# A change to a kernel

A Trainium2 kernel in raw Bass. Each change is traced through the code before it is run; then its result is given, and at the end why.

## The inputs

From the reference program:

~~~python
D_MODEL = 1024
BATCH = 1
SEQ = 256
DEPTH = 1
HEAD_DIM = 64
NSA_HEADS = 8
NSA_KV_HEADS = 2
NSA_GROUP = NSA_HEADS // NSA_KV_HEADS
SB_HEADS = 8
CMP_BLOCK = 32
CMP_STRIDE = 16
CMP_HIDDEN = HEAD_DIM
SEL_BLOCK = 64
SEL_TOPK = 16
WINDOW = 512
NSA_QBLOCK = 64
SB_QBLOCK = 128
N_BUCKETS = 32
MAX_DISTANCE = 128
D_FF = 4 * D_MODEL
EPS = 1e-6
FORCED_BONUS = 1e4
NEG_BLOCK = -1e9
NEG_LOGIT = -1e30
Q_A_W = NSA_HEADS * HEAD_DIM
KV_A_W = NSA_KV_HEADS * HEAD_DIM
GATE_A_W = NSA_HEADS * 3
SB_W = SB_HEADS * HEAD_DIM
IN_SPLITS = (Q_A_W, KV_A_W, KV_A_W, KV_A_W, KV_A_W, KV_A_W, KV_A_W, GATE_A_W, SB_W, SB_W, SB_W, D_MODEL, D_MODEL)
IN_WIDTH = Q_A_W + 6 * KV_A_W + GATE_A_W + 3 * SB_W + 2 * D_MODEL
MEM_LEN = 256
CHUNK = 128
SG_GROUPS = 8
SG_GROUP_DIM = 64
SG_WIDTH = SG_GROUPS * SG_GROUP_DIM
MLA_HEADS = 8
MLA_NOPE = 64
MLA_ROPE = 32
MLA_V = 64
MLA_QK = MLA_NOPE + MLA_ROPE
MLA_Q_RANK = 384
MLA_KV_RANK = 256
MLA_WIDTH = MLA_HEADS * MLA_V
MEM_HEADS = 4
COL_U = 0
def setup_inputs(seed=0):
    out = dict(first_inputs(seed))
    for name, value in second_inputs(seed + 1).items():
        if name != "x":
            out[name + "_2"] = value
    return out
def setup_inputs(seed=0):
    import zlib
    import numpy as np
    out = dict(_drawn_inputs(seed))
    spreads = {}
    factors = {'rel_bias': 3.27,
     'norm1_g': 8.0,
     'norm2_g': 5.325,
     'cmp_k_w1': 3.374,
     'cmp_k_w2': 3.211,
     'q_norm_g': 8.0,
     'k_norm_g': 8.0,
     'ffn1_norm_2': 2.901,
     'mix_norm_2': 2.846,
     'b_gate_2': 21.573,
     'sg_ln_g_2': 39.058,
     'sg_ln_b_2': 64.0,
     'mla_cq_norm_2': 8.0,
     'mla_ckv_norm_2': 8.0,
     'mla_q_norm_2': 8.0,
     'mla_k_norm_2': 8.0,
     'mem_norm_2': 8.0,
     'mem_q_norm_2': 8.0,
     'mem_k_norm_2': 8.0,
     'ffn2_norm_2': 10.623,
     'sg_b_2': 6.536}
    for name, (base, spread) in spreads.items():
        noise = np.random.default_rng([zlib.crc32(name.encode()), seed]).standard_normal(out[name].shape)
        drawn = base * np.exp(spread * noise) if base else spread * noise
        out[name] = __import__('jax').numpy.asarray(drawn.astype(out[name].dtype))
    for name, factor in factors.items():
        out[name] = (out[name] * factor).astype(out[name].dtype)
    return out
~~~

## The kernel

This version passes the check below. Parts that the changes do not touch are left out, as marked.

~~~python
from contextlib import ExitStack
import numpy as np
import concourse.bass as bass
from concourse import mybir
F32 = mybir.dt.float32
F32R = mybir.dt.float32r
I32 = mybir.dt.int32
ACT = mybir.ActivationFunctionType
ALU = mybir.AluOpType
AX = mybir.AxisListType
P = 128
T = 256
TT = T // P
D = 1024
KD = D // P
HD = 64
DFF, DFF2 = 4096, 2816
KF, KF2 = DFF // P, DFF2 // P
NEG = -1e30
EPS = 1e-6
N_CMP = 15
# ... lines 22 to 24 left out
SLOT = 8
RAW_GATES = 4
MIX_BANKS = (3, 3, 4, 4, 5, 6)
W1_WIDE = 9
MIX_EARLY = len(MIX_BANKS)
C_BEFORE = ((0, 1, 2), (3, 4), (5, 6), (7,))
SPATIAL_AT = {2: (0,), 3: (1,), 4: (2,), 5: (3,), 6: (4,), 7: (5,), 8: (6, 7)}
SQ = 3
RING = 6
# ... lines 34 to 42 stand in the diff
BEFORE_FIRST = {"x_ss": 0, "bias": 1}
FIRST_SLOTS = 16
BIG = 12582912.0
TWO_PI = 6.283185307179586
# ... lines 47 to 53 left out
def span(first, n=P):
    return list(range(first, first + n))
# ... lines 56 to 62 left out
def stream_chunks():
    out = []
    def stationary(name, cols, rows):
        for r in rows:
            out.append((name, r, cols))
# ... lines 68 to 71 left out
    full = [span(k * P) for k in range(KD)]
    half = [span(k * P) for k in range(4)]
    for k in range(KD):
        for c in (C_VS, C_VW, *(C_VB + j * P for j in range(4)), C_KC, C_VC):
            out.append(("w_in", span(k * P), span(c)))
        for c in (C_KB, C_QB):
            for b in range(4):
                out.append(("w_in", span(k * P), span(c + b * P)))
    stationary("w_in", span(C_GA), full)
    for c in (C_KS, C_KW):
        stationary("w_in", span(c), full)
    for b in range(4):
        stationary("w_in", span(b * HD, HD) + span((4 + b) * HD, HD), full)
    for name in ("cmp_k_w1", "cmp_v_w1"):
        for j in range(CMP_CHUNKS):
            out.append((name, j, None))
    for c in (C_MA, C_MB):
        for b in range(KD):
            stationary("w_in", span(c + b * P), full)
# ... lines 91 to 100 stand in the diff
    moving("mem_w_kv_2", 512, 512, KD)
    for m in range(KF):
        stationary("mlp_w1", span(m * P), full)
    for m in range(KD):
        stationary("mlp_w2", span(m * P), [span(k * P) for k in range(KF)])
    def swiglu(gu, down):
        for m in range(KF2):
            stationary(gu, span(m * P), full)
            stationary(gu, span(DFF2 + m * P), full)
        for m in range(KD):
            stationary(down, span(m * P), [span(k * P) for k in range(KF2)])
# ... lines 112 to 198 left out
def plan_psum():
    where, used = {}, [0] * 8
    for name, b in [*BEFORE_FIRST.items(), *FIRST_BANKS.items()]:
        where[name] = (b, used[b])
# ... lines 203 to 215 left out
    for m, b in enumerate(MIX_BANKS):
        where[f"mix2_{m}"] = (b, used[b])
        used[b] += 1
    return where
def proj_names():
    out = ["ga", "ks", "kw", "qa0", "qa2", "qa3"]
    out += ["cmp_hid_k", "cmp_hid_v", "ma0", "cmp_turn_k", "cmp_turn_v"]
# ... lines 223 to 230 stand in the diff
    out += [f"w2_{m}" for m in range(KD)]
    def swiglu(p):
        return [f"{p}{w}{m}" for m in range(KF2) for w in "gu"] + [f"{p}d{m}" for m in range(KD)]
    out += swiglu("f1")
# ... lines 235 to 243 left out
def attn_names():
    out = [f"ss_{n}" for n in ("ks", "kw", "qa0", "qa1", "qa2", "qa3")]
    out += ["sbz0", "sbz1", "sbz2", "sbz3", "ss_cmp", "sbz4", "sbz5"]
    return out
def selection_names():
# ... lines 249 to 255 stand in the diff
        out += [f"mem_k{b}", f"ss_mem_k{b}"]
    out += ["mem_v0", "mem_v1"]
    out += ["ss_cq", "ss_ckv"] + [f"ss_qm{b}" for b in range(3)] + ["sv0", "sv1", "ss_qm3"]
    out += [f"ss_uq{h}" for h in range(8)]
# ... lines 260 to 274 left out
ROW_X, ROW_MEM, ROW_1, ROW_2, ROW_3, ROW_4 = range(6)
def build(nc, stream, ada, c_d, x_t, mem_t, cols_d, mats_d, buckets_d, table_d, pos_d, cmp_w2_d,
          cmp_pos_d, sg_w_d, sg_b_d, sg_ln_d, out_t):
    n_slots = stream.shape[0]
    where = plan_psum()
    with ExitStack() as ctx:
# ... lines 281 to 291 left out
        def R(ap):
            return bass.AP(rounded_view[ap.tensor.name], ap.offset, ap.ap)
# ... lines 294 to 301 left out
        rounded = sb_split("rounded", [P, HALVES * SLOT * P])
# ... lines 303 to 314 left out
        hidden, hidden_lo = body[:, 0::2, :], body[:, 1::2, :]
# ... lines 316 to 327 left out
        gates, merged = wide[:, 0:24, :], wide[:, 24:32, :]
# ... lines 329 to 333 left out
        row_rinv = sb("row_rinv", [P, T])
        part = sb("part", [P, 2, T])
# ... lines 336 to 381 left out
        ada_full = [sem(f"ada_full{i}") for i in range(ADA_RING)]
        ada_early_full = [sem(f"ada_early_full{i}") for i in range(len(spare))]
        ada_summed = sem("ada_summed")
        bank_full = [sem(f"bank_full{b}") for b in range(8)]
        bank_free = [sem(f"bank_free{b}") for b in range(8)]
        loaded = {n: sem(f"loaded_{n}") for n in ("c", "x", "x_end", "mem", "mem_end", "mem_back", "cols", "mats", "bias_in", "small", "pos", "sg", "bias")}
# ... lines 388 to 397 left out
        u_normed, u_rounded, u_ready = sem("u_normed"), sem("u_rounded"), sem("u_ready")
# ... lines 399 to 403 left out
        merged_raw, merged_rounded, merged_ready = sem("merged_raw"), sem("merged_rounded"), sem("merged_ready")
        silu_ready = sem("silu_ready")
        gate_scaled, half_copied = sem("gate_scaled"), sem("half_copied")
# ... lines 407 to 413 stand in the diff
        latent_ready, k_pe_ready = sem("latent_ready"), sem("k_pe_ready")
        rope_angle_ready, rope_ready = sem("rope_angle_ready"), sem("rope_ready")
        sg_var_ready, sg_dev_ready, sg_ln_ready = sem("sg_var_ready"), sem("sg_dev_ready"), sem("sg_ln_ready")
# ... lines 417 to 421 left out
        def full(eng, name):
            b, k = where[name]
            eng.wait_ge(bank_full[b], k + 1)
        def evacuated(eng, name):
            b, k = where[name]
            eng.wait_ge(bank_free[b], k + 1)
# ... lines 428 to 437 left out
        slot_at = {"x_ss": 0, **{f"u{k}": 2 * k for k in range(KD)}}
# ... lines 439 to 444 left out
        def splitter(split):
            at = {"next": 0}
            def ahead(name, reach=HALVES):
                while at["next"] < len(split_slots) and split_slots[at["next"]] < slot_at[name] + reach:
                    split(at["next"], split_slots[at["next"]])
                    at["next"] += 1
            return ahead
        def bank(name):
            return psum[where[name][0]]
        def free(ins, name):
            ins.then_inc(bank_free[where[name][0]], 1)
# ... lines 456 to 459 left out
        def chain(eng, s):
            n = [0]
            def step(ins):
                n[0] += 1
                ins.then_inc(s, 1)
                eng.wait_ge(s, n[0])
# ... lines 466 to 474 left out
        def _(sp):
            def load(r, i):
                sp.dma_start(ring[:, r * SLOT * P:(r + 1) * SLOT * P], stream[i]).then_inc(slot_full[r], 16)
# ... lines 478 to 485 left out
            for half, name in ((slice(0, 4), "x"), (slice(4, 8), "x_end")):
                sp.dma_start(x[:, half, :], x_t[:, half, :]).then_inc(loaded[name], 16)
            sp.dma_start(c_row, c_d).then_inc(loaded["c"], 16)
            sp.dma_start(cols[:, :], cols_d).then_inc(loaded["cols"], 16)
            sp.dma_start(buckets, buckets_d).then_inc(loaded["bias_in"], 16)
            sp.dma_start(table[:, :], table_d).then_inc(loaded["bias_in"], 16)
# ... lines 492 to 495 left out
            for k in range(RING // 2, KD):
                load_ada_early(k)
                if k + 1 == KD:
                    sp.dma_start(mats[:, 1:, :], mats_d[:, 1:, :]).then_inc(loaded["mats"], 16)
                for n in (2 * k, 2 * k + 1):
                    load_again(n)
                if k == KD // 2:
                    for half, name in ((slice(0, 4), "mem"), (slice(4, 8), "mem_end")):
                        sp.dma_start(mem_n[:, half, :], mem_t[:, half, :]).then_inc(loaded[name], 16)
            for n in range(FIRST_SLOTS, 3 * RING):
                load_again(n)
            sp.dma_start(cmp_w2, cmp_w2_d).then_inc(loaded["small"], 16)
            for e, rr in enumerate((LO, HI)):
                sp.dma_start(kc_ext.rearrange("p w h t -> p (w h) t")[rr, :, T - e:T - e + 32],
                             cmp_pos_d[rr, :].unsqueeze(1).to_broadcast([HD, 4, 32])).then_inc(loaded["small"], 16)
            sp.dma_start(pos_i[:, :], pos_d).then_inc(loaded["pos"], 16)
# ... lines 512 to 524 left out
        def _(pe):
            at = {"chunk": 0, "owed": 0, "squares": 0}
            def mm(out, lhs, rhs, start=False, stop=False):
                return nc.tensor.matmul(out, lhs, rhs, start=start, stop=stop, skip_group_check=True)
            def claim(name):
                b, k = where[name]
                if k:
                    pe.wait_ge(bank_free[b], k)
                return psum[b]
            def done(ins, name):
                ins.then_inc(bank_full[where[name][0]], 1)
# ... lines 536 to 544 left out
            def take(n=1):
                c = at["chunk"]
                slot, first = c // SLOT, c % SLOT * P
                if first == 0:
                    q = nth_split[slot]
                    pe.wait_ge(slot_split_by_pool if by_pool(q) else slot_split, splits_before(q + 1, by_pool(q)))
                at["chunk"] = c + n
                return (R(slot_round(nth_split[slot])[:, first:first + n * P]),
                        R(slot_weights(slot)[:, first:first + n * P]))
            def give_back(ins, chunk):
                n = chunk // SLOT - at["owed"]
                if n > 0:
                    ins.then_inc(slot_used, n)
                    at["owed"] += n
            def project(name, k, rhs, ready=None):
                ps = claim(name)
                hi, lo = rhs
                for i in range(k):
                    chunk = at["chunk"]
                    w_hi, w_lo = take()
                    if ready:
                        ready(i)
                    give_back(mm(ps[:, 0:T], w_hi, R(hi[:, i, :]), i == 0), chunk)
                    mm(ps[:, 0:T], w_hi, R(lo[:, i, :]))
                    ins = mm(ps[:, 0:T], w_lo, R(hi[:, i, :]), stop=i == k - 1)
                done(ins, name)
            def project_wide(name, k, rhs, ready=None):
                ps = claim(name)
                hi, lo = rhs
                for i in range(k):
                    chunk = at["chunk"]
                    w_hi, w_lo = take()
                    if ready:
                        ready(i)
                    if i % 2 == 0:
                        give_back(mm(ps[:, 0:2 * T], w_hi, both(hi[:, i, :], lo[:, i, :]), i == 0), chunk)
                        ins = mm(ps[:, 0:T], w_lo, R(hi[:, i, :]))
                    else:
                        give_back(mm(ps[:, 0:T], w_lo, R(hi[:, i, :])), chunk)
                        ins = mm(ps[:, 0:2 * T], w_hi, both(hi[:, i, :], lo[:, i, :]), stop=i == k - 1)
                done(ins, name)
            def project_first(name, rhs, rounded, ready, before, halfway=None):
                ps = claim(name)
                hi, lo = rhs
                chunk = at["chunk"]
                w_hi, w_lo = take(KD)
                for i in range(KD):
                    c = slice(i * P, (i + 1) * P)
                    pe.wait_ge(rounded, before + i + 1)
                    ins = mm(ps[:, 0:T], w_hi[:, c], R(hi[:, i, :]), i == 0)
                    if i == 0:
                        give_back(ins, chunk)
                    mm(ps[:, 0:T], w_lo[:, c], R(hi[:, i, :]))
                if halfway:
                    halfway()
                for i in range(KD):
# ... lines 601 to 606 stand in the diff
                for i in range(k):
                    if halfway and i == k // 2:
                        halfway()
                    chunk = at["chunk"]
                    w_hi, w_lo = take(width // P)
                    if ready:
                        ready(i)
                    for t in range(TT):
                        at_t = slice(t * P, (t + 1) * P)
                        ins = mm(ps[t][:, 0:width], R(hi[:, i, at_t]), w_hi, i == 0)
# ... lines 617 to 630 left out
            def sum_gathered(name, row):
                ps = claim(name)
                pe.wait_ge(row_gathered, row - ROW_1 + 1)
                n = gathered_blocks(row)
                mm(ps[:, 0:T], mat("ones"), row_squares[:, n - 1, :], True)
                for i in range(n, KD):
                    pe.wait_ge(row_squares_ready, row * KD + i + 1)
                    ins = mm(ps[:, 0:T], mat("ones"), row_squares[:, i, :], stop=i == KD - 1)
                done(ins, name)
            def sum_row(name, row, src):
                ps = claim(name)
                for i in range(KD):
                    pe.wait_ge(row_squares_ready, row * KD + i + 1)
                    ins = mm(ps[:, 0:T], mat("ones"), src[:, i, :], i == 0, i == KD - 1)
                done(ins, name)
            u_parts, hidden_parts, mem_parts = (u, u_lo), (hidden, hidden_lo), (mem_hi, mem_lo)
            pe.wait_ge(ones_ready, 1)
            sum_row("x_ss", ROW_X, merged)
            pe.wait_ge(loaded["bias_in"], 32)
# ... lines 650 to 667 left out
            def both_done(ins, k, a, b):
                if k == KD - 1:
                    ins.then_inc(bank_full[FIRST_BANKS[a]], 2)
# ... lines 671 to 674 left out
            for k in range(KD):
                chunk = at["chunk"]
                w_hi, w_lo = take(SLOT)
                pe.wait_ge(u_ready, ROW_X * KD + k + 1)
# ... lines 679 to 688 left out
                chunk = at["chunk"]
                w_hi, w_lo = take(SLOT)
# ... lines 691 to 704 left out
            pe.wait_ge(loaded["mats"], 16)
# ... lines 706 to 709 left out
            pe.wait_ge(loaded["small"], 48)
            for w, n in enumerate("kv"):
# ... lines 712 to 716 left out
                for i in range(CMP_CHUNKS):
                    chunk = at["chunk"]
# ... lines 719 to 840 left out
            project("mb0", KD, u_parts)
            sb_values(3)
            def up_sb(m):
                project(f"up_sb{m}", 4, (attn_b, attn_b_lo1), (lambda i: evacuated(pe, f"sbo{i}")) if m == 0 else None)
            for i in range(8):
                if i:
                    project(f"mb{i}", KD, u_parts)
                if i and i % 2 == 0:
                    nsa_values(i // 2 - 1)
                if i == 7:
                    up_sb(0)
# ... lines 852 to 857 stand in the diff
                if m % 2:
# ... lines 859 to 880 stand in the diff
                for m in range(KD):
                    project_wide(f"{p}d{m}", KF2, hidden_parts, (lambda i: pe.wait_ge(hidden_ready, before + i + 1)) if m == 0 else None)
            swiglu("f1", ROW_2, KF)
            raw_parts = (raw, raw_lo)
            project_first("cq0", raw_parts, raw_rounded, raw_ready, 0, lambda: sum_gathered("x3_ss", ROW_3))
            project("cq1", KD, raw_parts)
            project("cq2", KD, raw_parts)
            project_first("ckv0", u_parts, u_rounded, u_ready, ROW_3 * KD)
            sum_squares("cq", "ones", 3)
            project("ckv1", KD, u_parts)
            project("kr", KD, u_parts)
# ... lines 892 to 902 left out
            for h in range(8):
                project(f"uq{h}", 3, (latent, latent_lo), (lambda i: pe.wait_ge(latent_ready, i + 1)) if h == 0 else None)
# ... lines 905 to 912 left out
            for b in range(RAW_GATES):
                project(f"uk{b}", 2, kv_latent, (lambda i: pe.wait_ge(latent_ready, 4 + i)) if b == 0 else None)
# ... lines 915 to 1001 left out
            def mix_step(m, k):
                chunk = at["chunk"]
                w_hi, w_lo = take()
# ... lines 1005 to 1015 left out
            for m in range(MIX_EARLY):
# ... lines 1017 to 1021 left out
                if m not in (0, 2):
                    ins.then_inc(bank_full[MIX_BANKS[m]], MIX_BANKS.count(MIX_BANKS[m]))
# ... lines 1024 to 1027 left out
        def _(pool):
            def load_ada(first, last):
                for n in range(first, last):
                    pool.wait_ge(ada_summed, ADA_EARLY + max(n - ADA_RING + 1, 0))
                    pool.dma_start(ada_ring[:, n % ADA_RING, :], ada[ADA_EARLY + n]).then_inc(ada_full[n % ADA_RING], 16)
            at = {"q": first_of_pool, "gathered": 0}
# ... lines 1034 to 1043 left out
            load_ada(0, ADA_RING)
            pool.wait_ge(bias_stored, 16)
            pool.dma_start(bias, bass.AP(bias_rows.tensor, bias_rows.offset, [[1, P], [512, 8], [1, T]])
                           ).then_inc(loaded["bias"], 16)
            load_ada(ADA_RING, ADA_RING + ADA_IN_KEYS)
            pool.wait_ge(u_rounded, (ROW_MEM + 1) * KD)
            pool.dma_start(mem_parts_kept[0], R(mem_n)).then_inc(mem_stored, 16)
            pool.wait_ge(u_ready, (ROW_MEM + 1) * KD)
            pool.dma_start(mem_parts_kept[1], R(mem_n_lo)).then_inc(mem_stored, 16)
            pool.wait_ge(bias_cmp_filled, 1)
# ... lines 1054 to 1060 stand in the diff
                    at["q"] += 1
                    if by_pool(q):
                        split_slot(q)
            def gather_squares(row, last, meanwhile=None):
                for i in range(1, gathered_blocks(row)):
                    split_slots_until(f"{last}{i}")
                    pool.wait_ge(row_squares_ready, row * KD + i + 1)
                    ins = pool.tensor_tensor(row_squares[:, i, :], row_squares[:, i - 1, :], row_squares[:, i, :], ALU.add)
                    if i < gathered_blocks(row) - 1:
                        at["gathered"] += 1
                        ins.then_inc(row_gathering, 1)
                        pool.wait_ge(row_gathering, at["gathered"])
                        if meanwhile:
                            meanwhile(i)
                ins.then_inc(row_gathered, 1)
                if meanwhile:
                    meanwhile(gathered_blocks(row) - 1)
            split_slots_until("mb0")
# ... lines 1079 to 1084 stand in the diff
            load_ada(ADA_UP, ADA_MIX)
            gather_squares(ROW_1, "mix", lambda i: load_ada(ADA_MIX + i - 1, ADA_MIX + i))
            split_slots_until("mem_v1")
            load_ada(ADA_MIX + gathered_blocks(ROW_1) - 1, 48 - ADA_EARLY)
            pool.wait_ge(ada_summed, 48)
            pool.dma_start(sg_w[:, :, :], sg_w_d).then_inc(loaded["sg"], 16)
            pool.dma_start(sg_ln[:, :, :], sg_ln_d).then_inc(loaded["sg"], 16)
            pool.memset(lines[:, :], 0.0).then_inc(lines_cleared, 1)
            pool.wait_ge(lines_cleared, 1)
            pool.dma_start(sg_b, sg_b_d).then_inc(loaded["sg"], 16)
            pool.wait_ge(loaded["sg"], 48)
# ... lines 1096 to 1101 left out
        def _(act):
            n_squares, n_rinv, n_row = [0], [0], [0]
            step = chain(act, act_step)
            a = nc.scalar.activation
            def round_slot(q, n):
                act.wait_ge(slot_full[n % RING], 16 * (n // RING + 1))
                if q >= HALVES:
                    act.wait_ge(slot_used, split_slots[q - HALVES] + 1)
                a(R(slot_round(q)), slot_weights(n), ACT.Copy).then_inc(slot_rounded, 1)
            ahead = splitter(round_slot)
            def output(name, reach=HALVES):
                ahead(name, reach)
                full(act, name)
            def taken(name):
                ahead(name)
                evacuated(act, name)
# ... lines 1118 to 1132 left out
            def row_square(dst, src, ready=None):
                for i in range(KD):
                    if ready:
                        ready(i)
                    a(dst[:, i, :], src[:, i, :], ACT.Square).then_inc(row_squares_ready, 1)
            def row_inv(name, reach=HALVES):
# ... lines 1139 to 1141 left out
                evacuated(act, name)
                a(row_rinv[:, :], log_ms[:, :], ACT.Exp, scale=-0.5).then_inc(row_rinv_ready, 1)
                act.wait_ge(row_rinv_ready, n_row[0])
            def round_row(row, hi, lo):
                for i in range(KD):
                    act.wait_ge(u_normed, (row - (row > ROW_2)) * KD + i + 1)
                    a(R(hi[:, i, :]), lo[:, i, :], ACT.Copy).then_inc(u_rounded, 1)
            def shift_row(row, shift, meanwhile=None):
                for i in range(KD):
                    if meanwhile and i in (2, 6):
                        ahead(meanwhile, i // 6)
# ... lines 1153 to 1160 stand in the diff
                src = bank(name)[:, :].rearrange("p (b s d) -> p b s d", s=2, d=HD)
                dst = dst.rearrange("p (b s) c -> p b s c", s=2)
                a(dst[:, :, 0, 0:HD], src[:, :, 0, :], ACT.Copy)
                free(a(dst[:, :, 1, HD:P], src[:, :, 1, :], ACT.Copy), name)
            nc.scalar.preload_act_table_set("exp_and_others")
            act.wait_ge(loaded["x"], 16)
            row_square(merged, x, lambda i: act.wait_ge(loaded["x_end"], 16) if i == KD // 2 else None)
            act.wait_ge(loaded["c"], 16)
            a(c_tanh, c_row, ACT.Tanh, scale=0.5).then_inc(c_tanh_ready, 1)
            nc.scalar.preload_act_table_set("natural_log_exp_and_others")
            act.wait_ge(loaded["cols"], 16)
# ... lines 1172 to 1174 left out
            for k in range(KD):
# ... lines 1176 to 1178 left out
                a(R(u[:, k, :]), u_lo[:, k, :], ACT.Identity, bias=mod[:, k:k + 1]).then_inc(u_rounded, 1)
                if k >= KD // 2:
                    for i in (2 * k - KD, 2 * k + 1 - KD):
                        act.wait_ge(loaded["mem" if i < KD // 2 else "mem_end"], 16)
# ... lines 1183 to 1186 left out
            for t in range(TT):
                src = bank(f"vsw{t}")[:, t * T:(t + 1) * T].rearrange("p (r s d) -> p r s d", r=2, d=HD)
# ... lines 1189 to 1216 left out
            act.wait_ge(loaded["mats"], 16)
# ... lines 1218 to 1233 left out
            def exps(i, parts):
# ... lines 1235 to 1240 left out
                for k, (src, dst) in parts.items():
                    ins = a(dst, src, ACT.Exp, scale=-1.0 if i < 8 else 1.0, bias=stats[:, i % 2, 0, k:k + 1], accum_out=stats[:, i % 2, 1, k:k + 1])
                ins.then_inc(weights_raw, 1)
            def nsa_exp(i):
                w = nsa_weights[i % 2]
                at = [w[:, 0:128], w[:, 128:256], w[:, 256:512], w[:, 512:768], w[:, 768:768 + N_CMP], w[:, 784:784 + N_CMP]]
                exps(i, {k: (s, s) for k, s in enumerate(at)})
            act.wait_ge(mem_stored, 32)
            sb_log(0)
# ... lines 1250 to 1264 stand in the diff
                    output("cmp_out_k")
                    a(cmp_k[:, 0, 0:N_CMP], bank("cmp_out_k")[:, 0:N_CMP], ACT.Copy)
                    free(a(cmp_k[:, 1, 0:N_CMP], bank("cmp_out_k")[:, 0:N_CMP], ACT.Square), "cmp_out_k")
                    output("cmp_out_v")
# ... lines 1269 to 1272 left out
                if h == 2:
                    output("ss_cmp")
# ... lines 1275 to 1282 left out
            for i in range(8):
# ... lines 1284 to 1287 left out
                for br, c in enumerate("sw"):
                    output(f"nsat{i}{c}")
# ... lines 1290 to 1292 left out
                if i % 2 == 0:
                    taken(f"ma{i + 1}")
                    a(gates[:, i:i + 2, :], gates[:, i:i + 2, :], ACT.Tanh, scale=0.5).then_inc(tanh_ready, 1)
            def round_merged(before, lo, first=None, then=None):
                for m in range(KD):
                    if first:
                        first(m)
                    if before == 0 or m == 0:
                        ahead(f"{'up_sb' if before == 0 else 'br_c'}{m}")
                    act.wait_ge(merged_raw, before + m + 1)
                    a(R(merged[:, m, :]), lo[:, m, :], ACT.Copy).then_inc(merged_rounded, 1)
                    if before and m < KD - 1:
                        ahead(f"br_c{m + 1}")
                    if then:
                        then(m)
            def round_hidden(i):
                a(R(hidden[:, i, :]), hidden_lo[:, i, :], ACT.Copy).then_inc(hidden_rounded, 1)
# ... lines 1310 to 1324 left out
            def copy_half(dst, name):
                output(name)
                a(dst, bank(name)[:, T:2 * T], ACT.Copy).then_inc(half_copied, 1)
# ... lines 1328 to 1338 left out
            act.wait_ge(hidden_raw, KF)
            round_hidden(KF - 1)
            def round_and_square(row, last, i, gain, after):
# ... lines 1342 to 1344 left out
                a(R(u[:, i, :]), x[:, i, :], ACT.Copy, scale=col(gain, i)).then_inc(u_rounded, 1)
# ... lines 1346 to 1354 left out
            def swiglu(p, before):
                for m in range(KF2):
                    if m == 0:
                        taken(f"{p}g0")
                    else:
                        if m >= 2:
                            act.wait_ge(hidden_raw, before + m - 1)
                        copy_half(part[:, m % 2, :], f"{p}g{m}")
                        act.wait_ge(hidden_raw, before + m)
                        round_hidden(m - 1)
# ... lines 1365 to 1371 stand in the diff
            swiglu("f1", KF)
            def round_raw(i):
                taken(f"f1d{i}")
# ... lines 1375 to 1412 left out
            for h in range(1, 8):
                square(f"uq{h}")
                inv_rms(f"uq{h - 1}", 96, lambda: taken(f"qm{h + 1}") if h < 3 else act.wait_ge(normed, h - 2))
# ... lines 1416 to 1462 left out
            for i in range(12):
                if i < 10:
                    two_gates(2 * i + RAW_GATES)
                if i < RAW_GATES:
                    taken(f"gate{i}")
                    a(gates[:, i, :], gates[:, i, :], ACT.Tanh, scale=0.5, bias=half_bias[:, i:i + 1]).then_inc(raw_gate_ready, 1)
# ... lines 1469 to 1484 left out
        def _(dve):
            v = nc.vector
            step = chain(dve, dve_step)
# ... lines 1488 to 1495 left out
            def output(name):
                ahead(name)
                full(dve, name)
            def taken(name):
                ahead(name)
                evacuated(dve, name)
# ... lines 1502 to 1517 left out
            def norm_row(hi, lo, src, gain, row, shift=None, meanwhile=None):
                dve.wait_ge(row_rinv_ready, row + 1)
# ... lines 1520 to 1524 left out
                for i in range(KD):
                    dve.wait_ge(u_rounded, row * KD + i + 1)
# ... lines 1527 to 1531 left out
                    ins.then_inc(u_ready, 1)
            def gains(name):
                return cols[:, AT[name]:AT[name] + KD]
            def ada_sum(w, j, c):
                at = j * KD + c
                v.tensor_tensor_reduce(out=w, in0=w, in1=c_row, scale=0.5, scalar=col("ada_b", at), op0=ALU.mult, op1=ALU.add,
                                       accum_out=mod[:, at:at + 1]).then_inc(ada_summed, 1)
            def ada_step():
                n = n_ada[0]
                n_ada[0] += 1
                dve.wait_ge(ada_full[n % ADA_RING], 16 * (n // ADA_RING + 1))
                ada_sum(ada_ring[:, n % ADA_RING, :], 2 + n // KD, n % KD)
                if n == KD - 1:
                    dve.wait_ge(ada_summed, ADA_EARLY + KD)
                    v.tensor_scalar(mod[:, ada_part(2)], mod[:, ada_part(2)], 0.5, None, ALU.mult).then_inc(mod_ready, 1)
                if n == 3 * KD - 1:
                    dve.wait_ge(ada_summed, ADA_EARLY + 3 * KD)
                    v.scalar_tensor_tensor(out=mod[:, ada_part(4)], in0=mod[:, ada_part(4)], scalar=1.0, in1=gains("norm2_g"),
                                           op0=ALU.add, op1=ALU.mult).then_inc(mod_ready, 1)
            v.memset(mat("ones"), 1.0).then_inc(ones_ready, 1)
            dve.wait_ge(loaded["cols"], 16)
            v.tensor_scalar(half_bias[:, :], cols[:, AT["b_gate_2"]:AT["b_gate_2"] + 24], 0.5, None, ALU.mult).then_inc(half_bias_ready, 1)
            dve.wait_ge(loaded["c"], 16)
# ... lines 1555 to 1567 left out
            def low_part_of_u(i):
                dve.wait_ge(u_rounded, ROW_X * KD + i + 1)
                v.scalar_tensor_tensor(out=R(u_lo[:, i, :]), in0=u_lo[:, i, :], scalar=mod[:, i:i + 1], in1=R(u[:, i, :]),
                                       op0=ALU.add, op1=ALU.subtract).then_inc(u_ready, 1)
# ... lines 1572 to 1611 left out
            before = mat("before")
            def softplus(h):
# ... lines 1614 to 1616 left out
                step(v.scalar_tensor_tensor(out=w[:, 2, :], in0=bank(f"sbz{h}")[:, 0:384], scalar=0.0, in1=w[:, 1, :],
                                            op0=ALU.max, op1=ALU.add))
                v.tensor_tensor(w[:, 2, 0:P], w[:, 2, 0:P], before, ALU.mult)
                v.tensor_tensor(w[:, 2, T:T + P], w[:, 2, T:T + P], before, ALU.mult).then_inc(softplus_ready, 1)
            softplus(0)
# ... lines 1622 to 1628 stand in the diff
                        for s, rr in enumerate((LO, HI)):
# ... lines 1630 to 1636 stand in the diff
                        v.tensor_copy(gate_t[:, :, 2 * t:2 * t + 2], g[:, :, 1:3])
                        v.tensor_scalar(gate_t[:, :, 4 + t], g[:, :, 0], col("sees_a_block", t), None, ALU.mult).then_inc(gate_t_ready, 1)
                if h == 2:
                    ahead("ss_cmp")
                    dve.wait_ge(cmp_rinv_ready, 1)
                    for s, rr in enumerate((LO, HI)):
# ... lines 1643 to 1686 left out
            dve.wait_ge(loaded["bias"], 16)
# ... lines 1688 to 1694 left out
            for i in range(8):
                if i < 6:
                    nsa_logits(i + 2)
                if i < 7:
# ... lines 1699 to 1704 stand in the diff
                dve.wait_ge(merged_rounded, n + 1)
                v.tensor_tensor(R(lo[:, m, :]), lo[:, m, :], R(merged[:, m, :]), ALU.subtract).then_inc(merged_ready, 1)
            def rest_of_hidden(n, i):
                dve.wait_ge(hidden_rounded, n + 1)
                v.tensor_tensor(R(hidden_lo[:, i, :]), hidden_lo[:, i, :], R(hidden[:, i, :]), ALU.subtract).then_inc(hidden_ready, 1)
            for m in range(KD):
                dve.wait_ge(tanh_ready, m // 2 + 1)
                taken(f"mb{m}")
                for n, g, dst in ((f"up_nsa{m}", m, merged_lo1[:, m, :]), (f"up_sb{m}", 8 + m, part[:, m % 2, :])):
                    output(n)
                    free(v.scalar_tensor_tensor(out=dst, in0=gates[:, g, :], scalar=1.0, in1=bank(n)[:, 0:T],
# ... lines 1716 to 1718 left out
                v.tensor_tensor(merged_lo1[:, m, :], merged_lo1[:, m, :], part[:, m % 2, :], ALU.add).then_inc(merged_raw, 1)
# ... lines 1720 to 1744 left out
            def rope_steps():
                dve.wait_ge(loaded["pos"], 16)
# ... lines 1747 to 1767 left out
            def add_half(dst, name, copies):
                dve.wait_ge(half_copied, copies)
                free(v.tensor_tensor(dst, bank(name)[:, 0:T], dst, ALU.add), name)
                evacuated(dve, name)
            steps = rope_steps()
            for m in range(KF):
                if m < KD:
                    ada_step()
                if m < W1_WIDE:
                    taken(f"w1_{m}")
                    v.tensor_tensor(hidden_lo[:, m, :], part[:, m % 2, :], part[:, m % 2, :], ALU.mult).then_inc(hidden_raw, 1)
# ... lines 1779 to 1793 left out
            def add_and_split(last, gate, gain, row, reach_later=False):
                def low_part(i):
                    dve.wait_ge(u_rounded, row * KD + i + 1)
                    v.scalar_tensor_tensor(out=R(u_lo[:, i, :]), in0=x[:, i, :], scalar=gain[:, i:i + 1], in1=R(u[:, i, :]),
                                           op0=ALU.mult, op1=ALU.subtract).then_inc(u_ready, 1)
# ... lines 1799 to 1816 left out
            def scale_raw(b):
                full(dve, f"cq{b}")
                free(v.tensor_tensor(latent[:, b, :], bank(f"cq{b}")[:, 0:T], row_rinv[:, :], ALU.mult), f"cq{b}")
# ... lines 1820 to 1822 left out
            def swiglu(p, row, before):
                dve.wait_ge(row_rinv_ready, row + 1)
                for m in range(KF2):
                    output(f"{p}g{m}")
# ... lines 1827 to 1838 stand in the diff
                for m in range(KD):
                    ahead(f"{p}d{m}")
                    for _ in range(5):
                        next(steps, None)
                    add_both(f"{p}d{m}", m, 0.5)
                    if row == ROW_2 and m:
                        raw_low_part(m - 1)
                if row == ROW_2:
                    raw_low_part(KD - 1)
            swiglu("f1", ROW_2, KF)
# ... lines 1849 to 1851 left out
            for first, n, last, sums, meanwhile in ((0, 3, "cq2", "ss_cq", "ckv1"), (3, 2, "ckv1", "ss_ckv", "qm0")):
# ... lines 1853 to 1855 left out
                for i in range(first, first + n):
                    ahead(meanwhile)
                    z, lo = latent[:, i, :], latent_lo[:, i, :]
# ... lines 1859 to 1865 left out
                    v.tensor_tensor(R(lo), lo, R(z), ALU.subtract).then_inc(latent_ready, 1)
# ... lines 1867 to 1874 left out
            v.tensor_tensor(kr[:, 1, :], kr[:, 1, :], part[:, 0, :], ALU.add).then_inc(k_pe_ready, 1)
# ... lines 1876 to 1884 left out
            def mla_q_norm(h):
                taken(f"uq{h}")
                r = take_rinv()
                v.tensor_tensor(pair_q[:, h, :], part[:, h % 2, :], r, ALU.mult).then_inc(normed, 1)
# ... lines 1889 to 1908 left out
            def sg_norm():
                ahead("su3")
                dve.wait_ge(sg_dev_ready, 1)
                dve.wait_ge(loaded["sg"], 48)
# ... lines 1913 to 1971 left out
            def add_branch(m):
                taken(f"br_b{m}")
                v.tensor_tensor(merged_lo2[:, m, :], merged_lo2[:, m, :], part[:, m % 2, :], ALU.add).then_inc(branches_added, 1)
# ... lines 1975 to 2002 left out
            for m in range(KD):
                gate_branch(part[:, m % 2, :], 2 * KD + m, f"br_c{m}", False)
                evacuated(dve, f"br_c{m}")
                v.tensor_tensor(merged_lo2[:, m, :], merged_lo2[:, m, :], part[:, m % 2, :], ALU.add).then_inc(merged_raw, 1)
# ... lines 2007 to 2013 left out
def lay_out(a):
# ... lines 2015 to 2021 left out
    src = dict(sq)
    for n in ("cmp_k_w1", "cmp_v_w1"):
        pairs = sq[n].reshape(2 * CMP_CHUNKS, P, HD)
        src[n] = np.concatenate([pairs[0::2], pairs[1::2]], axis=2)
    chunks = stream_chunks()
# ... lines 2027 to 2073 left out
~~~

## The check

Each version is built for the chip and then run in the instruction-level simulator with its race detector on. The run must end, and the outputs must be finite and agree with the reference within bounds. A version can fail by a data race, a semaphore race, a deadlock, NaN or inf, wrong values, a read of memory that it has not written, or a refusal by the build. The simulator fills memory that was never written with NaN and refuses most reads of bytes that still belong to an earlier tile. The race detector takes semaphore waits and drains, with what follows from them, as order. Queue order serves between TensorE's matmuls and transposes, except in the row-tile case below; on another engine it does not order a compute instruction's write after an earlier compute instruction's read, whatever the distance. It also counts as data races, when nothing orders them, two engines on one PSUM bank and 32-partition quadrant, reads included; two matmuls from different row tiles of one tiling mode into one bank and quadrant; and two Pool instructions in which different Q7 cores both read or both write the same 16 partitions, the cores being counted from each operand's start partition. A wait on an engine's compute instruction covers its earlier compute instructions. Most reads of SBUF or PSUM bytes last written under another tensor's name are refused, padding included.

## Change 1, to the kernel above

~~~diff
--- before.py
+++ after.py
@@ -34,9 +34,10 @@
 HALVES = 4
 ADA_RING = 3
 ADA_EARLY = 16
-ADA_SB = (2, 1, 1, 2, 1, 2, 0, 0)
-ADA_IN_KEYS, ADA_BEFORE_SB, ADA_IN_UP, ADA_IN_MIX = 2, 5, (0, 2, 4, 6), (0, 1, 2, 4, 5, 6)
-ADA_UP = ADA_BEFORE_SB + sum(ADA_SB) + ADA_RING
+ADA_SB = (0, 2, 2, 2, 1, 2, 0, 0)
+ADA_IN_KEYS, ADA_BEFORE_SB, ADA_IN_NSA, ADA_IN_UP, ADA_IN_MIX = 2, 5, (1, 3), (0, 2, 4), (0, 1, 2, 5, 6)
+ADA_NSA = ADA_BEFORE_SB + sum(ADA_SB) + ADA_RING
+ADA_UP = ADA_NSA + len(ADA_IN_NSA)
 ADA_MIX = ADA_UP + len(ADA_IN_UP)
 FIRST_BANKS = {"vsb0": 0, "vsb1": 1, "vsw0": 2, "vsw1": 2, "kc": 3, "vc": 3, "kb0": 4, "kb1": 4, "kb2": 5, "kb3": 5,
                "qb0": 6, "qb1": 6, "qb2": 7, "qb3": 7}
@@ -91,10 +92,11 @@
     for m in range(KD):
         if m == 0:
             stationary("w_up_sb", span(m * P), half)
+            stationary("mem_w_kv_2", span(m // 2 * P), full)
         stationary("w_up_nsa", span(m * P), [span(b * HD, HD) + span((4 + b) * HD, HD) for b in range(4)])
         if m:
             stationary("w_up_sb", span(m * P), half)
-        if m % 2 == 0:
+        if m and m % 2 == 0:
             stationary("mem_w_kv_2", span(m // 2 * P), full)
     for m in range(KD):
         stationary("w_out", span(m * P), full)
@@ -223,8 +225,8 @@
     out += ["ga_turn", "ma1", "cmp_out_k", "cmp_out_v", "ma2", "ma3", "ma4"]
     return out
 def later_proj_names():
-    out = ["up_sb0", "up_nsa1", "up_nsa0", "up_sb1"]
-    for m in range(2, KD):
+    out = ["up_nsa0"]
+    for m in range(1, KD):
         out += [f"up_nsa{m}", f"up_sb{m}"]
     out += [f"mix{m}" for m in range(KD)]
     out += [f"w1_{m}" for m in range(KF)]
@@ -249,7 +251,7 @@
     out = [("sbz6", 1), ("sbz7", 2), ("sbo3", 1), ("ma5", 0), ("ma6", 0), ("ma7", 0)]
     for i in range(8):
         out += [(f"nsa{i}a", 3 + i % 2 * 2), (f"nsa{i}b", 4 + i % 2 * 2), (f"mb{i}", 0), (f"nsat{i}s", 2), (f"nsat{i}w", 7)]
-    return out + [(f"nsao{b}", 1) for b in range(4)]
+    return out + [(f"nsao{b}", 1) for b in range(4)] + [("up_sb0", 6)]
 def later_attn_names():
     out = []
     for b in range(4):
@@ -407,7 +409,7 @@
         def gated_before(before):
             return 0 if before == KF else KF2 - 1
         def halves_before(before):
-            return KF - W1_WIDE + (0 if before == KF else 2 * KF2 - 1)
+            return KF - W1_WIDE + (0 if before == KF else 2 * KF2 - 2)
         mask_rounded = sem("mask_rounded")
         lines_cleared = sem("lines_cleared")
         hidden_raw, hidden_rounded, hidden_ready = sem("hidden_raw"), sem("hidden_rounded"), sem("hidden_ready")
@@ -601,6 +603,31 @@
                     pe.wait_ge(ready, before + i + 1)
                     ins = mm(ps[:, 0:T], w_hi[:, i * P:(i + 1) * P], R(lo[:, i, :]), stop=i == KD - 1)
                 done(ins, name)
+            def project_first_two(names, rhs, rounded, ready, before, halfway=None):
+                hi, lo = rhs
+                ps, weights, chunks = [claim(n) for n in names], [], []
+                for n in names:
+                    chunks.append(at["chunk"])
+                    slot_at[n] = chunks[-1] // SLOT
+                    weights.append(take(KD))
+                for part_of_k in (range(KD - 1), range(KD - 1, KD)):
+                    for t, (w_hi, w_lo) in enumerate(weights):
+                        for i in part_of_k:
+                            c = slice(i * P, (i + 1) * P)
+                            pe.wait_ge(rounded, before + i + 1)
+                            ins = mm(ps[t][:, 0:T], w_hi[:, c], R(hi[:, i, :]), i == 0)
+                            if i == 0 and t == 0:
+                                give_back(ins, chunks[0])
+                            mm(ps[t][:, 0:T], w_lo[:, c], R(hi[:, i, :]))
+                for t, (w_hi, w_lo) in enumerate(weights):
+                    if t and halfway:
+                        halfway()
+                    for i in range(KD):
+                        pe.wait_ge(ready, before + i + 1)
+                        ins = mm(ps[t][:, 0:T], w_hi[:, i * P:(i + 1) * P], R(lo[:, i, :]), stop=i == KD - 1)
+                        if i == 0 and t:
+                            give_back(ins, chunks[1])
+                    ins.then_inc(bank_full[where[names[t]][0]], 1)
             def project_tokens(names, k, lhs, width, halfway=None, ready=None):
                 ps = [claim(n) for n in names]
                 hi, lo = lhs
@@ -852,6 +879,8 @@
                 nsa_turn(i)
                 if i % 2 == 0 and i < 6:
                     nsa_scores(i // 2 + 1)
+            pe.wait_ge(loaded["mem_back"], 32)
+            project("mem_k0", KD, mem_parts)
             nsa_values(3)
             for m in range(KD):
                 project(f"up_nsa{m}", 4, (attn_a, attn_a_lo1), (lambda i: evacuated(pe, f"nsao{i}")) if m == 0 else None)
@@ -859,22 +888,19 @@
                     sum_squares(f"mem_k{m // 2}", "ones")
                 if m:
                     up_sb(m)
-                else:
-                    pe.wait_ge(loaded["mem_back"], 32)
-                if m % 2 == 0:
+                if m and m % 2 == 0:
                     project(f"mem_k{m // 2}", KD, mem_parts)
             for m in range(KD):
                 project(f"mix{m}", KD, (merged, merged_lo1), (lambda i: pe.wait_ge(merged_ready, i + 1)) if m == 0 else None)
             project_tokens(["mem_v0", "mem_v1"], KD, mem_parts, 512, lambda: sum_gathered("x1_ss", ROW_1))
-            project_first("w1_0", u_parts, u_rounded, u_ready, ROW_1 * KD)
-            for m in range(1, KF):
+            project_first_two(("w1_0", "w1_1"), u_parts, u_rounded, u_ready, ROW_1 * KD)
+            for m in range(2, KF):
                 (project_wide if m >= W1_WIDE else project)(f"w1_{m}", KD, u_parts)
             for m in range(KD):
                 project_wide(f"w2_{m}", KF, hidden_parts, (lambda i: pe.wait_ge(hidden_ready, i + 1)) if m == 0 else None)
             def swiglu(p, row, before):
-                project_first(f"{p}g0", u_parts, u_rounded, u_ready, row * KD)
-                sum_gathered(f"x{row - ROW_1 + 1}_ss", row)
-                project_wide(f"{p}u0", KD, u_parts)
+                project_first_two((f"{p}g0", f"{p}u0"), u_parts, u_rounded, u_ready, row * KD,
+                                  lambda: sum_gathered(f"x{row - ROW_1 + 1}_ss", row))
                 for m in range(1, KF2):
                     project_wide(f"{p}g{m}", KD, u_parts)
                     project_wide(f"{p}u{m}", KD, u_parts)
@@ -1054,7 +1080,8 @@
             pool.wait_ge(loaded["bias"], 16)
             for t, seen in enumerate((P // CMP_STRIDE - 1, N_CMP)):
                 pool.tensor_copy(bias_cmp[:, :, t, 0:seen], backwards(bias, (seen - 1) * CMP_STRIDE, seen, CMP_STRIDE)).then_inc(lines_ready, 1)
-            load_ada(ADA_RING + ADA_IN_KEYS, ADA_UP)
+            evacuated(pool, "cmp_hid_k")
+            load_ada(ADA_RING + ADA_IN_KEYS, ADA_NSA)
             def split_slots_until(name):
                 while at["q"] < len(split_slots) and split_slots[at["q"]] < slot_at[name] + HALVES:
                     q = at["q"]
@@ -1079,6 +1106,7 @@
             evacuated(pool, "sbz7")
             pool.wait_ge(mem_stored, 32)
             pool.dma_start(R(mem_hi), mem_parts_kept[0]).then_inc(loaded["mem_back"], 16)
+            load_ada(ADA_NSA, ADA_UP)
             split_slots_until("mb5")
             evacuated(pool, "nsa7a")
             pool.dma_start(R(mem_lo), mem_parts_kept[1]).then_inc(loaded["mem_back"], 16)
@@ -1153,8 +1181,8 @@
                     act.wait_ge(u_normed, (row - (row > ROW_2)) * KD + i + 1)
                     a(R(u[:, i, :]), u_lo[:, i, :], ACT.Identity,
                       bias=mod[:, shift * 8 + i:shift * 8 + i + 1]).then_inc(u_rounded, 1)
-            def copy(dst, name, src=None, **kw):
-                output(name)
+            def copy(dst, name, src=None, reach=HALVES, **kw):
+                output(name, reach)
                 free(a(dst, bank(name)[:, 0:T] if src is None else src, ACT.Copy, **kw), name)
             def spread_heads(dst, name):
                 output(name)
@@ -1250,15 +1278,15 @@
             for h in range(8):
                 if h == 7:
                     nc.scalar.preload_act_table_set("exp_and_others")
-                copy(gates[:, h, :], f"ma{h}")
+                copy(gates[:, h, :], f"ma{h}", reach=HALVES if h else HALVES - 1)
                 if h == 0:
                     nc.scalar.preload_act_table_set("exp_and_others")
                     for w, n in enumerate("kv"):
-                        output(f"cmp_turn_{n}")
+                        output(f"cmp_turn_{n}", HALVES - 1)
                         for s, rr in enumerate((LO, HI)):
                             ins = a(cmp_tanh[rr, w, 0:N_CMP], bank(f"cmp_turn_{n}")[rr, s * N_CMP:(s + 1) * N_CMP], ACT.Tanh, scale=0.5)
                         ins.then_inc(cmp_tanh_ready, 1)
-                    output("ga_turn")
+                    output("ga_turn", HALVES - 1)
                     free(a(gate_tanh[:, :, :], bank("ga_turn")[:, 0:48].rearrange("p (t g) -> p t g", t=TT), ACT.Tanh, scale=0.5), "ga_turn")
                     nc.scalar.preload_act_table_set("natural_log_exp_and_others")
                 if h == 1:
@@ -1365,7 +1393,10 @@
                         ahead(f"{p}u{m}")
                         act.wait_ge(gate_scaled, gated_before(before) + m)
                     a(part[:, m % 2, :], part[:, m % 2, :], ACT.Silu).then_inc(silu_ready, 1)
-                    copy_half(hidden_lo[:, m, :], f"{p}u{m}")
+                    if m:
+                        copy_half(hidden_lo[:, m, :], f"{p}u{m}")
+                    else:
+                        ahead(f"{p}u0")
                 ahead(f"{p}u{KF2 - 1}")
                 act.wait_ge(hidden_raw, before + KF2)
                 round_hidden(KF2 - 1)
@@ -1622,7 +1653,7 @@
             for h in range(8):
                 if h == 0:
                     for w, n in enumerate("kv"):
-                        ahead(f"cmp_turn_{n}")
+                        ahead(f"cmp_turn_{n}", HALVES - 1)
                         dve.wait_ge(cmp_tanh_ready, w + 1)
                         th = cmp_tanh[:, w, 0:N_CMP]
                         step(v.tensor_scalar(th, th, 0.5, 0.5, ALU.mult, ALU.add))
@@ -1630,7 +1661,7 @@
                             ins = v.tensor_tensor(cmp_turned[rr, w, 0:N_CMP], cmp_tanh[rr, w, 0:N_CMP],
                                                   bank(f"cmp_turn_{n}")[rr, s * N_CMP:(s + 1) * N_CMP], ALU.mult)
                         free(ins, f"cmp_turn_{n}")
-                    taken("ga_turn")
+                    evacuated(dve, "ga_turn")
                     step(v.tensor_scalar(gate_tanh[:, :, :], gate_tanh[:, :, :], 0.5, 0.5, ALU.mult, ALU.add))
                     for t in range(TT):
                         g = gate_tanh[:, t, :].rearrange("p (h r) -> p h r", r=3)
@@ -1699,6 +1730,8 @@
                     nsa_scale(i + 1)
                 if i and i % 2 == 0:
                     split_output(attn_a[:, i // 2 - 1, :], attn_a_lo1[:, i // 2 - 1, :], f"nsao{i // 2 - 1}")
+                if i in ADA_IN_NSA:
+                    ada_step()
                 ahead(f"nsat{i}w")
             split_output(attn_a[:, 3, :], attn_a_lo1[:, 3, :], "nsao3")
             def rest_of_merged(n, m, lo):
@@ -1827,12 +1860,16 @@
                     if m == 0:
                         free(v.tensor_tensor(part[:, 0, :], bank(f"{p}g0")[:, 0:T], row_rinv[:, :], ALU.mult), f"{p}g0")
                     else:
-                        add_half(part[:, m % 2, :], f"{p}g{m}", halves_before(before) + 2 * m)
+                        add_half(part[:, m % 2, :], f"{p}g{m}", halves_before(before) + 2 * m - 1)
                         v.tensor_tensor(part[:, m % 2, :], part[:, m % 2, :], row_rinv[:, :], ALU.mult).then_inc(gate_scaled, 1)
                         rest_of_hidden(before + m - 1, m - 1)
                     output(f"{p}u{m}")
-                    add_half(hidden_lo[:, m, :], f"{p}u{m}", halves_before(before) + 2 * m + 1)
-                    step(v.tensor_tensor(hidden_lo[:, m, :], hidden_lo[:, m, :], row_rinv[:, :], ALU.mult))
+                    if m == 0:
+                        free(v.tensor_tensor(hidden_lo[:, 0, :], bank(f"{p}u0")[:, 0:T], row_rinv[:, :], ALU.mult), f"{p}u0")
+                        evacuated(dve, f"{p}u0")
+                    else:
+                        add_half(hidden_lo[:, m, :], f"{p}u{m}", halves_before(before) + 2 * m)
+                        step(v.tensor_tensor(hidden_lo[:, m, :], hidden_lo[:, m, :], row_rinv[:, :], ALU.mult))
                     dve.wait_ge(silu_ready, before - KF + m + 1)
                     v.tensor_tensor(hidden_lo[:, m, :], hidden_lo[:, m, :], part[:, m % 2, :], ALU.mult).then_inc(hidden_raw, 1)
                 rest_of_hidden(before + KF2 - 1, KF2 - 1)
~~~

### Trace

1. The hunks, in order.
- Constants: `ADA_SB`, `ADA_IN_UP` and `ADA_IN_MIX` are redistributed; `ADA_IN_NSA` and `ADA_NSA` are new.
- `stream_chunks`: the first `mem_w_kv_2` block moves before `w_up_nsa` block 0.
- Name lists: `up_sb0` leaves the projection list and takes bank 6 at the end of the selection list.
- `halves_before` loses one for the second swiglu.
- PE: `project_first_two` is new, used for `w1_0/w1_1` and for `g0/u0`. `mem_k0` moves before `nsa_values(3)`.
- Pool: waits for `cmp_hid_k`, and `load_ada` is cut at `ADA_NSA`.
- ACT: shorter reach for `ma0`, `cmp_turn`, `ga_turn`; no `copy_half` for `u0`.
- DVE: same reach, `ga_turn` without `ahead`, `ada_step` at NSA trips 1 and 3, `u0` scaled straight from PSUM.

2. Ada counts. `sum(ADA_SB)` is 9 before and after. New `ADA_NSA` = 5+9+3 = 17, `ADA_UP` = 19, `ADA_MIX` = 22. DVE totals: 5, 14 after SB, 16 after NSA, 19 after UP, 24 after MIX, and 32 after eight `w1` trips. The old totals were 14, 18, 24, 32. The trip that reaches n = 23, `n == 3 * KD - 1`, is mix m = 6 both times, so the `mod_ready` increment stays there.

3. Can Pool and DVE block each other in the NSA loop? Load n needs n-2 sums. `load_ada(5, 17)` ends with n = 16, which needs 14, reached by the end of SB. The NSA steps consume indices 14 and 15, loaded in that call. `load_ada(17, 19)` needs 15 and 16 sums, the latter from DVE trip 3. Pool has already run `split_slots_until("mb0")`, which covers mb0 to mb3. DVE trip 3 needs logits of head 5, scored by PE at the end of trip 2, and at most `nsat3`, after mb3. PE reaches that without mb4, so the wait ends.

4. UP: n = 19, 20, 21 need 17, 18, 19 sums, made at m = 0, 2, 4. Formerly Pool stayed in this call until the step at m = 6, with no slot split between. The new last wait ends at m = 4.

5. MIX: `gather_squares(ROW_1, "mix", ...)` loads `ADA_MIX + i - 1`. At i = 1, 2, 3, 4 it needs 20, 21, 22, 23 sums, and a trip i = 5 would need 24; these come at m = 0, 1, 2, 5, 6. At i = 4 any slots that fall to Pool are split through mix7, so they do not keep PE from mix5; a trip i = 5 would reach one slot more, enough for mix6. A trip i = 6 would need 25, made only at `w1` m = 0. The value of `gathered_blocks(ROW_1)` and the rule `by_pool` are left out. `ins.then_inc(row_gathered, 1)` precedes the last `meanwhile`, so the sum itself is not held; whether a Pool slot of `mem_v` is held is not shown. This stays open as a risk.

6. The wait `evacuated(pool, "cmp_hid_k")`. DVE's first five steps use loads 0 to 4, issued before it, and Pool splits nothing before that point. With `ADA_SB[0]` = 0, the next load is wanted at h = 1, after the compression hidden product. No cycle shows.

7. Does the stream match PE? PE takes `up_sb0` (4 chunks), `mem_k0` (8), `up_nsa0` (4); `nsa_values` takes none. The new `stream_chunks` gives `w_up_sb` 4, `mem_w_kv_2` 8, `w_up_nsa` 4. The total of 16 is unchanged, so later whole-slot takes stay aligned. For m = 2, 4, 6 the order is as before.

8. `mem_k0` earlier. Its data wait, `pe.wait_ge(loaded["mem_back"], 32)`, moves with it. Pool's second DMA waits on `nsa7a`, which DVE evacuates at `nsa_logits(7)`, trip 5, from scores PE issued at trip 4. With mb5 in slot s, mem_k0 ends in s+4; `ahead("nsat6w")` from slot s+1 already covers s+4. So the weights do not depend on `nsao3`. Its bank comes from left-out lines of `plan_psum`; were it bank 1 behind `nsao3`, `claim` would hang. That cannot be read here.

9. `up_sb0` on bank 6: the previous user there is `nsa7b` (4 + 7 % 2 * 2 = 6), freed around trip 5, while PE claims at trip 7. Later names on bank 6 are counted after the selection list and issued after it, so the count order holds.

10. `project_first_two`, first call. Weights occupy two successive whole slots; `take(KD)` waits for each. With mix7 in slot M, mem_v occupies M+1..M+4, w1_0 is M+5 and w1_1 is M+6. `ahead` for mem_v1 reaches M+7; splitting M+7 needs M+3 released, which happens inside mem_v. Thus both takes succeed before any new release is required. Slot M+4 is released at t = 0, i = 0.

11. Arithmetic: for each t, hi·hi and lo·hi for i = 0..6, then i = 7, then hi·lo for 0..7. `start` is only at i = 0 in separate banks, so neither clears the other's written bits. All 24 products are present. `give_back(ins, chunks[1])` sits at the first low product of t = 1, when all of t = 0 is earlier in order; the Trainium skill's TensorE page states that matmuls complete in program order. The second slot is not released there.

12. The swiglu call: `halfway` runs between the two low groups. With g0 in slot G, `x2_ss` is now recorded near G+1, so ACT may split up to G+4, needing G released. PE releases G after the sum, which needs only squares and gathering, and after `u_ready`, issued by DVE before it waits on rinv. The chain PE → ACT → DVE is open-ended, no ring.

13. Half counts. ACT copies in f1: g1, u1, g2, u2... DVE waits base+1 for g1 (2·1-1) and base+2 for u1; at m = 21, base+41 and base+42. The total is 2·22-2 = 42, equal to the new `halves_before`. Both sides agree.

14. `u0` operands: PE writes only columns 0:T and DVE reads `[:, 0:T]`, one PSUM input and one SBUF. `evacuated(dve, ...)` orders the write before the product with `part`. In f1 the earlier readers of `hidden_lo[:, 0, :]` on PE, the w2 matmuls, precede u0 there, and `output` waits for u0. ACT no longer touches `u0`'s bank. `w1_1` was a narrow `project`, so its consumers see the same columns.

15. Shorter reach: with 3, `ma0` still covers two slots beyond it on ACT; DVE uses the same reach at `cmp_turn`. Later calls catch up with the default. `evacuated(dve, "ga_turn")` retains the data wait, and both splitters accept `reach`. The `copy` signature takes `reach` as a keyword in the changed call.

16. Weighing: every closed count agrees. The riskiest new access is DVE's `hidden_lo[:, 0, :]`, closed by `output(f"{p}u{m}")` and `evacuated(dve, f"{p}u0")`. The remaining dangers are hangs through the unseen bank of `mem_k0` and the unseen `gathered_blocks(ROW_1)`; no printed line makes either happen. The forecast is a pass, with deadlock as the main alternative.

Verdict before the run: it passes the check (chance of passing: 74 in 100).

### Result

The version deadlocked.

~~~text
DeadlockException: Deadlock detected!
simulate(): machine quiescent with 15 timeline(s) still parked — deadlock:
  Core 0: ACT waits for DVE, DVE waits for ACT.
  The program has branches, so an instruction said to be still to come may never run.
  Core 0: ACT is stuck at I-8672 (Activation, kernel.py:1331): merged_raw (Sem188) is 0 and must be >= 1. DVE I-11196 (TensorTensor, kernel.py:1752) would add 1, but comes 7 instructions after I-11183, where DVE is stuck; 15 more instructions would add to it.
  Core 0: DVE is stuck at I-11183 (TensorTensor, kernel.py:1525): slot_rounded (Sem107) is 43 and must be >= 44. ACT I-8675 (Activation, kernel.py:1138) would add 1, but comes 2 instructions after I-8672
~~~

## Trying a fix

ACT is stuck for merged_raw 1; DVE, which owes it, for slot_rounded 44; ACT's matching rounding is 2 instructions after its wait. In `round_merged`, ACT calls `ahead("up_sb0")` and then waits for DVE's first sum. The change puts eight `mem_k0` chunks between `up_sb0` and `up_nsa0`. If `up_sb0` fills half of slot S, `mem_k0` runs into S+1 and `up_nsa0` ends there; before, both shared S. With four slots of reach, ACT likely stops at S+3, while DVE's `output("up_nsa0")`, or already `nsao3`, wants S+4. The fault is set off by the moved `stationary("mem_w_kv_2", ...)` with ACT's guide unchanged. ACT must reach `up_nsa{m}` too before waiting. Shortening DVE's reach would mean guarding several calls, `nsao3` included. For m > 0 `up_sb{m}` still comes last.

~~~diff
--- before.py
+++ after.py
@@ -1326,4 +1326,6 @@
                     if first:
                         first(m)
+                    if before == 0:
+                        ahead(f"up_nsa{m}")
                     if before == 0 or m == 0:
                         ahead(f"{'up_sb' if before == 0 else 'br_c'}{m}")
~~~

ACT now rounds the slot that DVE asks for before it waits on `merged_raw`. Rounding S+4 needs slot S released, which PE does inside `mem_k0`, before `nsa_values(3)` and without any merged value. For m > 0 the added call splits nothing that `up_sb{m}` would not. The remaining risk is a second hang hidden behind the first: the unseen bank of `mem_k0`, Pool's loads against `gathered_blocks(ROW_1)`, or the pairs of `project_first_two`. A pass is more likely than not. Chance of passing: 73 in 100.

The patched version passed the check.

The run confirms that `ahead(f"up_nsa{m}")` before ACT's wait removes the deadlock and that no second fault stood behind it; the patched version was not run on a chip. It cures the fault and keeps the whole change. For m > 0 the new call splits nothing extra. ACT now waits for one more slot before its first `merged_raw` wait. That `nsao3` already asks for that slot guesses at the left-out `split_output`. The slot numbers S to S+4 also rest on left-out lines, those that set `slot_at` for these names. DVE's reach in the calls that it makes before its first sum, `output("up_nsa0")` and the `nsao3` call among them, is another place to mend, untried.

## Why change 1 failed

Before an engine waits for a peer's result, it must have rounded those of its own slots that the peer's `ahead` calls ask for ahead of that result. The rule comes from the code and the message. Before the change, one shared slot gave both marks the same reach. The ring consists of semaphore waits in the program itself, so a chip would hang too (not run); the Trainium skill's page on debugging hangs lists unsatisfiable semaphore waits as a cause.

The trace in hindsight. Step 7 went wrong by omission. It wrote "The total of 16 is unchanged, so later whole-slot takes stay aligned", which is true, but it checked the stream only against PE and the later takes. It did not ask which `ahead(name)` calls relied on `up_sb0` and `up_nsa0` sharing a slot.

Step 8 counted how far the weights of `mem_k0` are covered, and stopped before `up_nsa0` and the pair of ACT and DVE. Step 16's "every closed count agrees" left this count unmade. The hangs that steps 5, 8 and 16 held open, over `gathered_blocks(ROW_1)` and the bank of `mem_k0`, are not faults: the patched version keeps both arrangements and passes.

To carry over. When blocks of a shared weight stream are reordered, recompute the slot of each name used as a look-ahead mark. Check that, before an engine waits for a peer's result, it has rounded those of its own slots that the peer's look-ahead needs ahead of that result.
